# A change to a kernel

A Trainium2 kernel in raw Bass. Each change is traced through the code before it is run; then its result is given, and at the end why.

## The inputs

From the reference program:

~~~python
D_MODEL = 1024
BATCH = 1
SEQ = 512
DEPTH = 1
CHUNK = 64
EPS = 1e-6
ROPE_THETA = 10000.0
NEG_INF = -1e30
ATT_HEADS = 8
ATT_KV_HEADS = 2
ATT_HEAD_DIM = D_MODEL // ATT_HEADS
WINDOW = 128
WINDOW_CHUNKS = WINDOW // CHUNK
RET_HEADS = D_MODEL // 256
RET_QK_DIM = 256
RET_V_DIM = 512
PEER_HEADS = 8
N_KEYS = 128
N_EXPERTS = N_KEYS * N_KEYS
PEER_QUERY_DIM = 256
PEER_TOPK = 16
PEER_TOKEN_BLOCK = 128
PLE_DIM = 256
ATT_Q_W = ATT_HEADS * ATT_HEAD_DIM
ATT_KV_W = ATT_KV_HEADS * ATT_HEAD_DIM
RET_QK_W = RET_HEADS * RET_QK_DIM
RET_V_W = RET_HEADS * RET_V_DIM
IN_SPLITS = (ATT_Q_W, ATT_KV_W, ATT_KV_W, RET_QK_W, RET_QK_W, RET_V_W, RET_V_W, D_MODEL, D_MODEL)
IN_W = sum(IN_SPLITS)
kernel_name = "hybrid_swa_retention_peer_block"
_drawn_inputs = setup_inputs
def setup_inputs(seed: int = 0) -> dict:
    key = jax.random.key(seed)
    ks = jax.random.split(key, 20)
    f32 = jnp.float32
    nrm = lambda k, shape, scale: jax.random.normal(k, shape, f32) * scale
    gain = lambda k, shape: 1.0 + 0.02 * jax.random.normal(k, shape, f32)
    return {
        "x": nrm(ks[0], (BATCH, SEQ, D_MODEL), 1.0),
        "p": nrm(ks[1], (DEPTH, BATCH, SEQ, PLE_DIM), 1.0),
        "mix_norm": gain(ks[2], (DEPTH, D_MODEL)),
        "w_in": nrm(ks[3], (DEPTH, D_MODEL, IN_W), D_MODEL ** -0.5),
        "attn_sinks": nrm(ks[4], (DEPTH, ATT_HEADS), 1.0),
        "w_o_att": nrm(ks[5], (DEPTH, ATT_Q_W, D_MODEL), ATT_Q_W ** -0.5),
        "w_o_ret": nrm(ks[6], (DEPTH, RET_V_W, D_MODEL), RET_V_W ** -0.5),
        "w_out": nrm(ks[7], (DEPTH, D_MODEL, D_MODEL), D_MODEL ** -0.5),
        "ffn_norm": gain(ks[8], (DEPTH, D_MODEL)),
        "w_peer_query": nrm(ks[9], (DEPTH, D_MODEL, PEER_HEADS * PEER_QUERY_DIM), D_MODEL ** -0.5),
        "peer_sub_keys": nrm(ks[10], (DEPTH, 2, N_KEYS, PEER_QUERY_DIM // 2), (PEER_QUERY_DIM // 2) ** -0.5),
        "peer_down": nrm(ks[11], (DEPTH, N_EXPERTS, D_MODEL), D_MODEL ** -0.5),
        "peer_up": nrm(ks[12], (DEPTH, N_EXPERTS, D_MODEL), PEER_HEADS ** -0.5),
        "ple_norm": gain(ks[13], (DEPTH, D_MODEL)),
        "w_ple_gate": nrm(ks[14], (DEPTH, D_MODEL, D_MODEL), D_MODEL ** -0.5),
        "w_ple_proj": nrm(ks[15], (DEPTH, PLE_DIM, D_MODEL), PLE_DIM ** -0.5),
        "final_norm": gain(ks[16], (D_MODEL,)),
    }
def setup_inputs(seed=0):
    import zlib
    import numpy as np
    out = dict(_drawn_inputs(seed))
    spreads = {}
    factors = {'attn_sinks': 8.0, 'ple_norm': 38.508, 'final_norm': 8.173}
    for name, (base, spread) in spreads.items():
        noise = np.random.default_rng([zlib.crc32(name.encode()), seed]).standard_normal(out[name].shape)
        drawn = base * np.exp(spread * noise) if base else spread * noise
        out[name] = __import__('jax').numpy.asarray(drawn.astype(out[name].dtype))
    for name, factor in factors.items():
        out[name] = (out[name] * factor).astype(out[name].dtype)
    return out
~~~

## The kernel

This version passes the check below. Parts that the changes do not touch are left out, as marked.

~~~python
from contextlib import ExitStack
import numpy as np
import concourse.bass as bass
from concourse import mybir
F32 = mybir.dt.float32
F32R = mybir.dt.float32r
# ... lines 7 to 13 stand in the diff
PH, NKEY, TOPK = 8, 128, 16
PLE = 256
NEG = -1e30
P = 128
KT = D // P
TT = S // P
# ... lines 20 to 54 left out
UNIT = {k: n for n, k in enumerate(UNITS)}
DN0, UP0 = UNIT[("dn", 0)], UNIT[("up", 0)]
LEAD = 5
# ... lines 58 to 81 left out
for _k in OUT:
    if _k[0] in ("rv", "rg"):
        LAST_UNIT[_k] = UNIT[(_k[0], 4 * _k[1] + 3)]
    elif _k[0] == "wor":
        LAST_UNIT[_k] = UNIT[("wor", 4 * _k[1] + _k[2] // 2)]
    elif _k[0] == "av":
        LAST_UNIT[_k] = UNIT[("av", 1)]
    elif _k[0] == "pp":
# ... lines 90 to 93 left out
for _k, _n in OUT.items():
    if _k[0] in ("rv", "rg"):
        _units = range(LAST_UNIT[_k] - 3, LAST_UNIT[_k] + 1)
    elif _k[0] == "av":
# ... lines 98 to 102 left out
S_AT = [sum(S - P * i for i in range(j)) for j in range(TT)]
SMALL = 3 * P + 4 * KT + AH + 2 * NKEY + 32
SCRATCH = 15104
HALVES = (slice(0, S // 2), slice(S // 2, S))
TD = S - P
TDT = TD // P
NX = 16
TZ = TD - NX
TG = 32
NTG = TD // TG
# ... lines 113 to 144 stand in the diff
    return False, s if s < NMAIN else s - NX
def up_unit_of(n):
    return 15 * n // 16
FETCH_DOWN, FETCH_UP, ADD_UP_AT = {}, {}, {}
for _s, _u in enumerate(FETCH_AT):
    FETCH_DOWN.setdefault(DN0 + _u, []).append(_s)
for _n in range(NPAIR):
    FETCH_UP.setdefault(UP0 + LEAD + up_unit_of(_n), []).append(_n)
    ADD_UP_AT.setdefault(up_unit_of(_n) + AXPY_LAG, []).append(_n)
def block_program(nc, xT_d, w_d, small_d, rope_r_d, decay_d, rope_a_d, mask_d, pT_d, down_d, up_d, out_d):
    gate_d = nc.dram_tensor("gate_scratch", (NTG, P, NKEY * TG), F32, kind="Internal").ap()
    act_d = nc.dram_tensor("act_scratch", (NKEY // 2, P, 2 * TD), F32, kind="Internal").ap()
    x_d = nc.dram_tensor("x_scratch", (P, KT, S), F32, kind="Internal").ap()
    with ExitStack() as ctx:
        def sb(name, shape, dt=F32):
            return ctx.enter_context(nc.sbuf_tensor(name, shape, dt))
        def sem(name):
            return ctx.enter_context(nc.semaphore(name))
# ... lines 163 to 168 left out
        b_hi = sb("b_hi", [P, KT, S], F32R)
        b_lo = sb("b_lo", [P, KT, S], F32R)
        small = sb("small", [P, SMALL])
        ident, ones = small[:, 0:128], small[:, 128:256]
        iota = small[:, 256:384]
# ... lines 174 to 180 left out
        def cut(at, n):
            assert at + n <= SCRATCH, (at, n)
            return scr[:, at:at + n]
        def cut3(at, a, b):
            return cut(at, a * b).rearrange("p (a b) -> p a b", a=a)
        yacc = cut3(0, KT, S)
        tile2 = cut3(4096, 2, S)
        prod = cut(5120, S)
        sq = cut3(8704, 2, S)
        rrms = cut(10752, S)
        ssum = cut(11264, S)
# ... lines 192 to 196 left out
        r_v_hi, r_v_lo = b_hi[:, TT:, :], b_lo[:, TT:, :]
        r_prod = cut(9728, S)
        r_g = cut3(11776, TT, RDV)
        r_s_hi, r_s_lo = (b[:, 0:TT, :].rearrange("p a n -> p (a n)") for b in (b_hi, b_lo))
# ... lines 201 to 206 left out
        a_s = cut(8704, 2048).rearrange("p (b t k) -> p b t k", b=2, t=TT)
        a_pT = cut(10752, 1024).rearrange("p (t b q) -> p t b q", t=TT, b=2)
        rope_a = cut3(13824, 2, S)
        mask = cut(12800, 1024).rearrange("p (t k) -> p t k", t=TT)
        k_swap, q_swap = cut3(9728, 2, S), cut3(11776, 2, S)
# ... lines 212 to 224 stand in the diff
        expert_of = cut(14592, NPAIR).bitcast(U32)
        dots, gate_sparse, act_sparse = cut(14720, NPAIR), cut(14848, NPAIR), cut(14976, NPAIR)
        u_ring = xT.rearrange("p k t -> p (k t)").rearrange("p (r n) -> p r n", r=U_SLOTS)
        v_ring = cut3(6912, V_SLOTS, D)
        def v_slot(n):
            return v_ring[:, n % V_SLOTS, :]
        gsum = misc[:, 72:104]
# ... lines 232 to 246 stand in the diff
        gates = [x[:, 0:JQ * TD].rearrange("p (g j t) -> p g j t", g=NTG, j=JQ) for x in halves]
        acts = [x[:, JQ * TD:2 * JQ * TD].rearrange("p (j t) -> p j t", j=JQ) for x in halves]
        wgt = cut3(16 * TD, 2, TD)
        pT = cut3(10240, 2, S)
        y_tok = cut3(0, TT, D)
        pproj = [cut(at, S) for at in (*range(5632, 8704, S), *range(9728, 10752, S))]
        final = cut3(0, KT, S)
        bank = ctx.enter_context(nc.psum_tensor("bank", [P, 8, 512], F32))
# ... lines 255 to 287 left out
        max_ready, exp_ready, p_ready = sem("max_ready"), sem("exp_ready"), sem("p_ready")
        pt_done, pT_ready, pv_done = sem("pt_done"), sem("pT_ready"), sem("pv_done")
        qp_ready = sem("qp_ready")
# ... lines 291 to 297 stand in the diff
        ident_ready = sem("ident_ready")
        extra_ready, extra_dotted, extra_gelu = sem("extra_ready"), sem("extra_dotted"), sem("extra_gelu")
        filled, copies_ready = sem("filled"), sem("copies_ready")
        htok_done, expert_ready, dot_done = sem("htok_done"), sem("expert_ready"), sem("dot_done")
        u_landed = [sem(f"u_landed{i}") for i in range(U_SLOTS)]
        v_landed = [sem(f"v_landed{i}") for i in range(V_SLOTS)]
        keysT_ready, dots_gelu, act_sparse_ready = sem("keysT_ready"), sem("dots_gelu"), sem("act_sparse_ready")
# ... lines 305 to 308 left out
        gate_landed = [sem(f"gate_landed{i}") for i in range(3)]
# ... lines 310 to 315 left out
        dve_step = sem("dve_step")
        block = ctx.enter_context(nc.Block())
        w_rounds = w_d[0:NU // RAW * RAW].rearrange("(r s) p n -> s r p n", s=RAW)
        gate_quads = gate_d.rearrange("g p (i b n) -> b i p g n", b=2, n=JQ * TG)
        act_quads = act_d.rearrange("(i b a) p n -> b i p a n", b=2, a=2)
        gate_pairs = gate_d.rearrange("(i b) p n -> b i p n", b=2)
        act_pairs = act_d.rearrange("(i a) p n -> a i p n", a=STEP // 2)
# ... lines 323 to 331 stand in the diff
        YT_BANKS = (6, 7, 2, 3, 4, 5, 6, 7)
        def proj_bank(key):
            if key in ASIDE:
# ... lines 335 to 340 left out
        def wait_used(eng, u):
# ... lines 342 to 344 left out
            elif kind == "up":
# ... lines 346 to 370 left out
        def _(pool):
# ... lines 372 to 379 left out
            for u in range(first * RING, NU):
                pool.wait_ge(hi_done, u + 1)
                lower(u % RING).then_inc(lo_done, 1)
                for r in FETCH_DOWN.get(u, ()):
# ... lines 384 to 390 left out
                    elif n % TOPK == 0:
                        pool.wait_ge(expert_ready, n // TOPK + 1)
# ... lines 393 to 398 left out
                for n in FETCH_UP.get(u, ()):
                    if n == 0:
                        for b in range(2):
                            pool.wait_ge(gate_written[b], 16 * (NTG // 2))
# ... lines 403 to 409 left out
        def _(sc):
            ahead = [0]
            tiles = [0]
            def upper(u, u_mod):
# ... lines 414 to 417 left out
                nc.scalar.activation(w_hi[:, u_mod, :], raw[:, s, :], ACT.Copy).then_inc(hi_done, 1)
# ... lines 419 to 436 left out
            def swap_halves(r, dst):
                z = tile2[:, (tiles[0] - 1) % 2, :]
                for half in range(2):
                    at = slice(64 * half, 64 * half + 64)
                    other = slice(64 - 64 * half, 128 - 64 * half)
                    sc.dma_start(dst[at, r % 2, :], z[other]).then_inc(swapped[r % 2], 16)
# ... lines 443 to 455 left out
            def norm_upper(r, k):
                sc.wait_ge(normed_ready, KT * r + k + 1)
                nc.scalar.activation(h_hi[:, k, :], normed[:, k % 2, :], ACT.Copy).then_inc(h_hi_ready, 1)
# ... lines 459 to 475 left out
            def transposed_upper(i, cs):
                for c in cs:
                    sc.wait_ge(tr_done, 4 * i + c + 1)
                    nc.scalar.activation(b_hi[:, c, :], bank[:, 6 + c % 2, :], ACT.Copy).then_inc(b_hi_ready, 1)
            for i in range(RH):
# ... lines 481 to 488 left out
                for t in range(TT):
# ... lines 490 to 492 left out
                    nc.scalar.activation(r_v_hi[:, t, :], src, ACT.Copy).then_inc(rv_hi_ready, 1)
# ... lines 494 to 506 left out
            for t in range(TT):
                src = output(("av", t))
                nc.scalar.activation(a_v[:, t, :], src[:, 0:AKV * ADH], ACT.Copy).then_inc(av_ready, 1)
# ... lines 510 to 517 left out
            for i in range(AH + 4):
# ... lines 519 to 530 left out
                if 0 <= i - 3 < AH:
# ... lines 532 to 535 left out
                    nc.scalar.activation(a_pT.rearrange("p t b q -> p (t b q)"),
                                         bank[:, 5:7, :].rearrange("p a b -> p (a b)"), ACT.Copy).then_inc(pT_ready, 1)
                if 0 <= i - 4 < AH:
# ... lines 539 to 542 left out
                    nc.scalar.activation(b_hi[:, h, :], bank[:, 7, :], ACT.Copy).then_inc(b_hi_ready, 1)
            nc.scalar.activation(ident_r[:, :], ident, ACT.Copy).then_inc(ident_ready, 1)
            for m in range(1, KT):
                to_tile(("ga", m), ACT.Sigmoid)
            for m in range(KT):
                sc.wait_ge(yacc_ready, RH * KT + m + 1)
                nc.scalar.activation(h_hi[:, m, :], merged(m), ACT.Copy).then_inc(h_hi_ready, 1)
# ... lines 550 to 556 left out
            def key_scores(m):
# ... lines 558 to 560 left out
                nc.scalar.activation(s12[:, m % 8].rearrange("p t k -> p (t k)"), bank[:, 2 + m % 2, :],
                                     ACT.Copy).then_inc(s12_ready, 1)
# ... lines 563 to 573 left out
            for m in range(RAW_Q, 2 * PH):
                src = output(("pq", m))
                sc.wait_ge(ks_done, m - 1)
                nc.scalar.activation(tile2[:, m % 2, :], src, ACT.Copy).then_inc(qp_ready, 1)
# ... lines 578 to 580 left out
            key_scores(2 * PH - 1)
            run_ahead(DN0 + LEAD - 1)
            def gelu(i, c):
                e = STEP * i + c
                u = DN0 + LEAD + e
                if isinstance(i, int) and i == 0:
                    upper(u, u % RING)
                else:
                    sc.wait_ge(z_done, e - (RING - LEAD - 1))
                    upper(u, (DN0 + LEAD + c) % RING)
                sc.wait_ge(z_done, e + 1)
                if c % 2 == 0 and not (isinstance(i, int) and STEP * i + c < 4):
                    sc.wait_ge(act_written[c // 2 % 2], 32 * i + 16 * (c // 4))
                nc.scalar.activation(act[:, c % 4, 0:TZ], bank[:, c % 2, 0:TZ], ACT.Gelu_apprx_tanh).then_inc(act_ready, 1)
# ... lines 595 to 598 left out
            def stage_gates(j, q):
                b, t = q // (TG // 4), 4 * (q % (TG // 4))
                if t == 0 and not (isinstance(j, int) and j == 0):
                    sc.wait_ge(gate_written[b], 16 * j)
                sc.wait_ge(oh_used, 16 * j + (q + 1))
                nc.scalar.activation(stage[:, b, :, t:t + 4].rearrange("p j t -> p t j"), scattered(q),
                                     ACT.Copy).then_inc(stage_ready, 1)
            def store_gates(j, b):
                sc.wait_ge(stage_ready, 16 * j + 8 * (b + 1))
                sc.dma_start(gate_pairs[b][j], stage[:, b].rearrange("p j t -> p (j t)")).then_inc(gate_written[b], 16)
# ... lines 609 to 617 stand in the diff
            def gate_turn(j):
                for c in range(STEP):
                    stage_gates(j, 2 * c)
                    gelu(j + (FIRST_Z + 1), c)
                    stage_gates(j, 2 * c + 1)
                    if c == 1 and not (isinstance(j, int) and j == 0):
# ... lines 624 to 628 left out
            with sc.Fori(1, FIRST_Z) as i:
                gelu_turn(i)
            for c in range(STEP):
                if c < 2:
                    copies, h = ((copies_hi, h_hi), (copies_lo, h_lo))[c]
                    nc.scalar.activation(copies.rearrange("p k (g t) -> p k g t", t=NX),
                                         h[:, :, TZ:TD].unsqueeze(2).to_broadcast([P, KT, P // NX, NX]),
                                         ACT.Copy).then_inc(copies_ready, 1)
                if c == EXP_AT:
                    sc.wait_ge(top_ready, 1)
                    nc.scalar.activation(gate_s.rearrange("p t n -> p (t n)"), gate_s.rearrange("p t n -> p (t n)"),
                                         ACT.Exp).then_inc(gexp_ready, 1)
                if c == SELECT_AT:
# ... lines 642 to 647 stand in the diff
            for j in range(1, TOK_AT[0] + 1):
                gate_turn(j)
            sc.wait_ge(extra_dotted, 1)
            nc.scalar.activation(act_extra, dots_extra, ACT.Gelu_apprx_tanh).then_inc(extra_gelu, 1)
            with sc.Fori(TOK_AT[0] + 1, NTG // 2) as j:
                gate_turn(j)
            store_gates(NTG // 2 - 1, 1)
            sc.wait_ge(p_landed, 16)
            sc.wait_ge(oh_used, TD // 4)
            for k in range(2):
                nc.scalar.activation(b_hi[:, 6 + k, :], pT[:, k, :], ACT.Copy).then_inc(p_hi_ready, 1)
            def weight_upper(e, c):
                sc.wait_ge(wgt_ready, e + 1)
                if not isinstance(e, int) or e >= 4:
                    sc.wait_ge(up_done, e - 3)
                nc.scalar.activation(b_hi[:, c % 4, 0:TD], wgt[:, c % 2, :], ACT.Copy).then_inc(wgt_hi_ready, 1)
            def up_turn(i):
                last = i == NKEY // STEP - 1
                for c in range(STEP):
                    e = STEP * i + c
                    upper(UP0 + LEAD + e, (UP0 + LEAD + e) % RING)
                    if not last or c + AHEAD < STEP:
                        weight_upper(e + AHEAD, (c + AHEAD) % STEP)
                    if c % JQ == JQ - 1 and e // JQ + 3 < NKEY // JQ:
                        sc.wait_ge(wgt_ready, e + 1)
                        read_back(e // JQ + 3)
            for c in range(STEP):
                if c == STEP - 1:
# ... lines 676 to 684 stand in the diff
            nc.scalar.activation(dots, dots, ACT.Gelu_apprx_tanh).then_inc(dots_gelu, 1)
            read_back(2)
            for i in range(NKEY // STEP - 1):
                up_turn(i)
            sc.wait_ge(wgt_ready, NKEY - STEP)
            sc.dma_start(xT[:, :, :], x_d).then_inc(x_back, 16)
            up_turn(NKEY // STEP - 1)
            ahead[0] = UP0 + NKEY + LEAD
            def evict(t, b, at):
                nc.scalar.activation(y_tok[:, t, at], bank[:, b, :], ACT.Copy).then_inc(y_act_ready, 1)
            sc.wait_ge(wgt_ready, NKEY)
            sc.wait_ge(axpy_done, NPAIR)
            evict(TDT, 4, slice(0, 512))
            for t in range(TDT):
                if t < TDT - 1:
                    sc.wait_ge(up_tile_done, t + 1)
                else:
                    sc.wait_ge(up_done, NKEY)
                evict(t, UP_BANKS[t][0], slice(0, 512))
            def embed(m):
                src = output(("pp", m))
                nc.scalar.activation(pproj[m], src, ACT.Copy).then_inc(pproj_ready, 1)
# ... lines 707 to 735 left out
        def _(pe):
# ... lines 737 to 805 left out
            def retention_out(i):
                pe.wait_ge(b_ready, 4 * (i + 1))
                for m in range(KT):
                    columns(("wor", i, m), b_hi, b_lo, kt=4, u=UNIT[("wor", 4 * i + m // 2)],
                            at=P * (m % 2), width=2 * P)
# ... lines 811 to 920 left out
            for m in range(2 * PH):
# ... lines 922 to 926 left out
                if m == RAW_Q:
                    pe.wait_ge(ident_ready, 1)
                    token_rows(lambda h, k: h[:, k, TD:S])
# ... lines 930 to 933 left out
            key_scores(2 * PH - 1)
            def down(i, c, halfway=None):
                e = STEP * i + c
                pe.wait_ge(lo_done, e + (DN0 + 1))
                if isinstance(i, int) and i == 0 and c < 2:
# ... lines 939 to 942 left out
                for k in range(KT):
                    if k == KT // 2 and halfway is not None:
                        halfway()
                    ins = mm3(bank[:, c % 2, 0:TZ], w_hi[:, s, P * k:P * k + P], w_lo[:, s, P * k:P * k + P],
                              h_hi[:, k, 0:TZ], h_lo[:, k, 0:TZ], k == 0, k == KT - 1)
                ins.then_inc(z_done, 1)
            def down_turn(i):
                for c in range(STEP):
                    down(i, c)
            def scatter(j, q):
                pe.wait_ge(oh_ready, 16 * j + (q + 1))
# ... lines 954 to 962 stand in the diff
                for c in range(STEP):
                    down(j + (FIRST_Z + 1), c, halfway=lambda: scatter(j, 2 * c))
                    scatter(j, 2 * c + 1)
                    if isinstance(j, int) and (j, c) == REP_AT:
                        pe.wait_ge(dot_done, NMAIN)
                        pe.wait_ge(copies_ready, 2)
                        token_rows(lambda h, k: (copies_hi if h is h_hi else copies_lo)[:, k, :])
                    if isinstance(j, int) and (j, c) == TOK_AT:
                        pe.wait_ge(dot_done, NMAIN + NX)
                        token_rows(lambda h, k: h[:, k, TD:S])
            down_turn(0)
            with pe.Fori(1, FIRST_Z) as i:
                down_turn(i)
            for c in range(SELECT_AT):
                down(FIRST_Z, c)
            pe.wait_ge(s12_ready, 2 * PH)
            pe.wait_ge(sel_ready, 1)
            for t in range(TDT):
                for a in range(2):
                    nc.tensor.transpose(bank[:, 2 + a, P * t:P * t + P], sel_s[:, t, a, :], ident)
                ins = nc.tensor.transpose(bank[:, 6, P * t:P * t + P], gate_s[:, t, :], ident)
            ins.then_inc(selT_done, 1)
            for c in range(SELECT_AT, STEP):
                down(FIRST_Z, c)
            for j in range(TOK_AT[0] + 1):
                scatter_turn(j)
            with pe.Fori(TOK_AT[0] + 1, NTG // 2) as j:
                scatter_turn(j)
            down_turn(NKEY // STEP - 1)
            pe.wait_ge(stage_ready, TD // 4)
            def up(i, c):
# ... lines 994 to 997 left out
                last = isinstance(i, int) and i > 0 and c == STEP - 1
                s = (UP0 + c) % RING
                for t in range(TDT):
                    a = slice(P * t, P * t + P)
                    for n, b in enumerate(UP_BANKS[t]):
                        if first and b == 0:
                            pe.wait_ge(act_ready, NKEY)
# ... lines 1005 to 1035 left out
            last = UNIT[("pg", KT - 1)]
            pe.wait_ge(lo_done, last + 1)
# ... lines 1038 to 1046 left out
        def _(ve):
            steps = [0]
            tiles = [0]
            def step(ins):
                steps[0] += 1
                ins.then_inc(dve_step, 1)
                ve.wait_ge(dve_step, steps[0])
            counts = {}
            def mark(ins, signal):
                counts[signal.name] = counts.get(signal.name, 0) + 1
                ins.then_inc(signal, 1)
                ve.wait_ge(signal, counts[signal.name])
            tt, ts, stt = nc.vector.tensor_tensor, nc.vector.tensor_scalar, nc.vector.scalar_tensor_tensor
            done = [0]
            def dot():
# ... lines 1062 to 1064 left out
                if r in (0, NMAIN, NMAIN + NX):
                    ve.wait_ge(htok_done, 1 + (r >= NMAIN) + (r >= NMAIN + NX))
                ve.wait_ge(u_landed[r % U_SLOTS], 16 * (r // U_SLOTS + 1))
                row = u_ring[:, r % U_SLOTS, :]
# ... lines 1069 to 1074 left out
            def together(instructions, more=False):
                for ins in instructions:
                    steps[0] += 1
                    ins().then_inc(dve_step, 1)
                if more:
                    dot()
                ve.wait_ge(dve_step, steps[0])
            def gained_lower(r, k, lo, hi):
                ve.wait_ge(u_hi_ready, KT * r + k + 1)
                stt(out=lo[:, k, :], in0=xT[:, k, :], scalar=gains[:, r, k:k + 1], in1=hi[:, k, :].bitcast(F32),
                    op0=ALU.mult, op1=ALU.subtract).then_inc(u_ready, 1)
            def add_square(r, k):
                if k > 0:
# ... lines 1088 to 1091 left out
                    tt(ssum if k == KT - 1 else total, total, sq[:, k % 2, :], ALU.add).then_inc(sq_used, 1)
# ... lines 1093 to 1177 left out
            for i in range(RH):
# ... lines 1179 to 1192 left out
                for j in range(TT):
                    ve.wait_ge(rs_done, TT * i + j + 1)
                    n = S - P * j
                    at = slice(S_AT[j], S_AT[j] + n)
# ... lines 1197 to 1269 left out
            for m in range(KT):
                key = ("out", m)
                wait_output(ve, key)
                mark(tt(xT[:, m, :], proj_bank(key), xT[:, m, :], ALU.add), x_ready)
                ve.sem_inc(free_of(key), 1)
                if m > 0:
                    gained_lower(1, m - 1, b_lo, b_hi)
                    add_square(1, m - 1)
            gained_lower(1, KT - 1, b_lo, b_hi)
            add_square(1, KT - 1)
            def scaled_query(m):
# ... lines 1281 to 1284 left out
                mark(tt(tile2[:, m % 2, :], proj_bank(key), rrms, ALU.mult), qp_ready)
                ve.sem_inc(free_of(key), 1)
            norm_scale(1)
            nc.vector.memset(act[:, :, TZ:TD], 1.0).then_inc(filled, 1)
            scaled_query(0)
            step(nc.vector.tensor_copy(iota_p, iota))
            norm(1, {2: lambda: scaled_query(1), 6: lambda: scaled_query(2)})
            scaled_query(RAW_Q - 1)
            def best(lists, more=0):
                def each(f, dot_after):
                    together([lambda a=a: f(*a) for a in lists], dot_after)
                each(lambda src, rest, v, p: nc.vector.max(v[:, 0:8], src), more > 0)
                each(lambda src, rest, v, p: nc.vector.max_index(p[:, 0:8], v[:, 0:8], src), more > 1)
# ... lines 1298 to 1337 stand in the diff
                    dot()
            g4 = gate_s.rearrange("p t (h k) -> p (t h) k", h=PH)
            top3 = top.rearrange("p t h k -> p (t h) k")
            mark(tt(g4, top3, top3[:, :, 0:1].to_broadcast([P, TT * PH, TOPK]), ALU.subtract), top_ready)
            next_dots(DOTS_EXP)
            ve.wait_ge(gexp_ready, 1)
            step(nc.vector.tensor_reduce(gsum, g4, AX_X, ALU.add))
            step(nc.vector.reciprocal(gsum, gsum))
            mark(tt(g4, g4, gsum.unsqueeze(2).to_broadcast([P, TT * PH, TOPK]), ALU.mult), sel_ready)
# ... lines 1347 to 1379 stand in the diff
                        ve.wait_ge(dot_done, NMAIN + NX)
# ... lines 1381 to 1391 stand in the diff
                ve.wait_ge(p_hi_ready, k + 1)
                mark(tt(b_lo[:, 4 + k, :], pT[:, k, :], b_hi[:, 6 + k, :].bitcast(F32), ALU.subtract), p_split)
            next_dots(NLAST)
            def axpy(n):
                ve.wait_ge(v_landed[n % V_SLOTS], 16 * (n // V_SLOTS + 1))
                a = act_sparse[:, n:n + 1]
                if n == 0:
                    ins = ts(y_sparse, v_slot(n), a, None, ALU.mult)
                else:
                    ve.wait_ge(axpy_done, n)
                    ins = stt(out=y_sparse, in0=v_slot(n), scalar=a, in1=y_sparse, op0=ALU.mult, op1=ALU.add)
                ins.then_inc(axpy_done, 1)
            def weigh(e):
                c = e % STEP
                if e >= 2:
# ... lines 1407 to 1413 stand in the diff
                   gates[r][:, :, c % JQ, :], ALU.mult).then_inc(wgt_ready, 1)
                if e == AXPY_LAG - 1:
                    ve.wait_ge(dots_gelu, 1)
                    mark(tt(act_sparse, dots, gate_sparse, ALU.mult), act_sparse_ready)
# ... lines 1418 to 1420 left out
                tt(b_lo[:, c % 4, 0:TD], wgt[:, c % 2, :], b_hi[:, c % 4, 0:TD].bitcast(F32),
                   ALU.subtract).then_inc(wgt_split, 1)
            for e in range(NKEY):
                weigh(e)
            def evict(t, b, at):
                nc.vector.tensor_copy(y_tok[:, t, at], bank[:, b, :]).then_inc(y_dve_ready, 1)
            ve.wait_ge(axpy_done, NPAIR)
            evict(TDT, 5, slice(512, 1024))
            for t in range(TDT):
                if t < TDT - 1:
                    ve.wait_ge(up_tile_done, t + 1)
                else:
                    ve.wait_ge(up_done, NKEY)
                evict(t, UP_BANKS[t][1], slice(512, 1024))
            ve.wait_ge(x_back, 16)
            for m in range(KT + 2):
                if m < KT:
                    ve.wait_ge(yT_done, m + 1)
                    tt(xT[:, m, :], bank[:, YT_BANKS[m], :], xT[:, m, :], ALU.add).then_inc(up_added, 1)
# ... lines 1440 to 1467 left out
            for k in range(KT):
                stt(out=final[:, k, :], in0=xT[:, k, :], scalar=gains[:, 3, k:k + 1], in1=bank[:, 7, :],
                    op0=ALU.mult, op1=ALU.mult).then_inc(final_ready, 1)
# ... lines 1471 to 1537 left out
~~~

## The check

Each version is built for the chip and then run in the instruction-level simulator with its race detector on. The run must end, and the outputs must be finite and agree with the reference within bounds. A version can fail by a data race, a semaphore race, a deadlock, NaN or inf, wrong values, a read of memory that it has not written, or a refusal by the build. The simulator fills memory that was never written with NaN and refuses most reads of bytes that still belong to an earlier tile. The race detector takes semaphore waits and drains, with what follows from them, as order. Queue order serves between TensorE's matmuls and transposes, except in the row-tile case below; on another engine it does not order a compute instruction's write after an earlier compute instruction's read, whatever the distance. It also counts as data races, when nothing orders them, two engines on one PSUM bank and 32-partition quadrant, reads included; two matmuls from different row tiles of one tiling mode into one bank and quadrant; and two Pool instructions in which different Q7 cores both read or both write the same 16 partitions, the cores being counted from each operand's start partition. A wait on an engine's compute instruction covers its earlier compute instructions. Most reads of SBUF or PSUM bytes last written under another tensor's name are refused, padding included.

## Change 1, to the kernel above

~~~diff
--- before.py
+++ after.py
@@ -7,7 +7,7 @@
 U32 = mybir.dt.uint32
 ALU = mybir.AluOpType
 ACT = mybir.ActivationFunctionType
-AX_X = mybir.AxisListType.X
+AX_X, AX_XY = mybir.AxisListType.X, mybir.AxisListType.XY
 D, S, CHUNK, EPS = 1024, 512, 64, 1e-6
 AH, AKV, ADH = 8, 2, 128
 RH, RDK, RDV = 4, 256, 512
@@ -113,32 +113,38 @@
 JQ = 4
 STEP = 8
 FIRST_Z = 8
-EXP_AT, SELECT_AT = 3, 6
+EXP_AT, SELECT_AT = 4, 6
 AHEAD = 2
 RAW_Q = 4
 NPAIR = PH * TOPK
+WIDE_ROWS, NARROW = 4, 4
+NWIDE = WIDE_ROWS * TOPK
+NCAND = NWIDE + (TOPK - WIDE_ROWS) * NARROW
 U_SLOTS = 4
 V_SLOTS = 6
 PLAIN_HEADS = 4
-DOTS_DECODE, DOTS_HEAD = 2, 13
+DOTS_DECODE, DOTS_HEAD = 2, 15
 DOTS_EXP, DOTS_SELECT = 4, 4
 DOTS_EARLY = (PH - 1) * DOTS_DECODE + (PH - PLAIN_HEADS) * DOTS_HEAD + DOTS_EXP + DOTS_SELECT
-ODD = tuple(range(1, TG // 2, 2))
-DOT_QUADS = ((2, 2, 2, 2, 2, 2, 7, 9, 11, 13, 15), ODD, (1, 3, 5, 11, 13, 15)) + 3 * (tuple(sorted(ODD + (4, 10))),)
-NMAIN = DOTS_EARLY + DOT_QUADS[0].count(2)
+DOT_QUADS = ((1, 3, 5, 8, 9, 11, 12, 14, 15),
+             (0, 2, 3, 5, 6, 8, 9, 11, 12, 13),
+             (2, 4, 6, 8, 9, 11, 13, 15),
+             (1, 3, 4, 6, 8, 9, 11, 13, 15),
+             (1, 3, 4, 6, 8, 9, 11, 13, 15),
+             (1, 3, 4, 6, 8, 9, 11, 13, 15))
+NMAIN = DOTS_EARLY + 3
 NROWS = NPAIR + NX
-REP_AT, TOK_AT = (0, 1), (2, 4)
+REP_AT, TOK_AT, EXTRA_TURN = (0, 2), (1, 7), 5
 NGATE = sum(map(len, DOT_QUADS))
 NLAST = NROWS - DOTS_EARLY - NGATE
 AXPY_LAG = 8
-EARLY_FETCH = (8, 8, 9, 9, 11, 11, 14, 15, 15, 16, 16, 17, 18, 18, 21, 22, 22, 23, 24, 25, 26, 28, 29, 30, 31,
-               31, 32, 32, 33, 34, 34, 37, 37, 38, 38, 40, 42, 42, 44, 45, 47, 47, 48, 48, 49, 49, 51, 51, 53, 53,
-               54, 54, 55, 57, 57, 59, 59, 60, 60, 61, 62, 62, 63, 66, 66, 67, 68, 68, 70, 70, 72, 72, 73, 73)
-FETCH_AT = EARLY_FETCH + (74, 74, 75, 75, 76, 76)
-FETCH_AT += tuple(STEP * (FIRST_Z + 1 + j) + q // 2 + 3 for j in range(len(DOT_QUADS)) for q in DOT_QUADS[j])[6:]
-FETCH_AT += tuple(NKEY - STEP + 3 + 8 * i // NLAST for i in range(NLAST))
-assert len(EARLY_FETCH) == DOTS_EARLY and len(FETCH_AT) == NROWS
-assert all(x <= y for x, y in zip(FETCH_AT, FETCH_AT[1:])) and FETCH_AT[-1] < NKEY + LEAD
+FETCH_AT = (2, 2, 3, 3, 6, 7, 8, 9, 10, 10, 12, 12, 13, 14, 15, 16, 16, 18, 18, 19, 20, 22, 23, 24, 25,
+            26, 26, 27, 27, 28, 29, 29, 30, 31, 32, 33, 34, 35, 35, 36, 38, 39, 40, 41, 42, 42, 43, 43, 44, 45,
+            46, 46, 47, 48, 49, 50, 51, 52, 52, 54, 55, 56, 56, 57, 57, 58, 59, 60, 61, 62, 63, 63, 64, 65, 66,
+            67, 69, 70, 71, 71, 72, 72, 74, 75, 75, 76, 76, 77, 78, 80, 80, 81, 82, 83, 83, 84, 85, 85, 86, 87,
+            88, 88, 89, 90, 90, 93, 94, 95, 96, 96, 97, 98, 99, 100, 101, 102, 103, 104, 104, 105, 106, 107, 108, 109, 110,
+            111, 112, 112, 113, 114, 115, 116, 117, 118, 119, 120, 120, 121, 122, 123, 123, 124, 124, 125)
+assert len(FETCH_AT) == NROWS and all(x <= y for x, y in zip(FETCH_AT, FETCH_AT[1:])) and FETCH_AT[-1] < NKEY + LEAD
 def row_of(s):
     if NMAIN <= s < NMAIN + NX:
         return True, s - NMAIN
@@ -212,13 +218,13 @@
         smax, negmax, psum4, esink, rden = (misc[:, 48 + 4 * n:52 + 4 * n] for n in range(5))
         s12 = cut(5632, 4096).rearrange("p (m t k) -> p m t k", m=8, t=TT)
         taken = cut(1024, 1024).rearrange("p (t k) -> p t k", t=TT)
-        cand = cut(0, 1024).rearrange("p (t k) -> p t k", t=TT)
+        cand = cut(0, TT * NCAND).rearrange("p (t k) -> p t k", t=TT)
         val = cut(9728, 1024).rearrange("p (t m k) -> p t m k", t=TT, m=2 * PH)
         idx = cut(10752, 1024).bitcast(U32).rearrange("p (t m k) -> p t m k", t=TT, m=2 * PH)
         top = cut(2048, 512).rearrange("p (t h k) -> p t h k", t=TT, h=PH)
-        pos = cut(2560, 512).bitcast(U32).rearrange("p (t h k) -> p t h k", t=TT, h=PH)
-        posu = cut(3072, 128).bitcast(U32).rearrange("p (t a k) -> p t a k", t=TT, a=2)
-        posf = cut(3200, 128).rearrange("p (t a k) -> p t a k", t=TT, a=2)
+        pos = cut(2560, 512).bitcast(U32).rearrange("p (h t k) -> p h t k", t=TT, h=PH)
+        posu = cut(5120, 512).bitcast(U32)
+        posf = cut(3072, 512)
         pick = cut(0, 2048).rearrange("p (n j) -> p n j", j=TOPK)
         sel_s = cut(11776, 1024).rearrange("p (t a n) -> p t a n", t=TT, a=2)
         gate_s = cut(3584, 512).rearrange("p (t n) -> p t n", t=TT)
@@ -232,15 +238,16 @@
         two_halves, turned = cut3(8192, 2, NX), cut3(8224, 2, NX)
         copies_hi, copies_lo = (b.rearrange("p a n -> p (a n)").rearrange("p (k n) -> p k n", n=P)
                                 for b in (b_hi[:, 4:6, :], b_lo[:, 6:8, :]))
+        gates_s = cut(8320, TD)
         expert_extra = cut(8256, NX).bitcast(U32)
         ids_extra, dots_extra, act_extra = cut(8272, NX), cut(8288, NX), cut(8304, NX)
         stage = cut(0, 8192).rearrange("p (b j t) -> p b j t", b=2, t=TG)
         keysT = cut3(8704, 2, TD)
-        onehots = [b[:, 0:4, :].rearrange("p a n -> p (a n)").rearrange("p (b n q k) -> p b n q k", b=2, q=4, n=2)
-                   for b in (b_hi, b_lo)]
+        onehots = [b[:, 2 * n:2 * n + 2, :].rearrange("p a n -> p (a n)").rearrange("p (q x k) -> p q x k", q=2, k=P)
+                   for b in (b_hi, b_lo) for n in range(2)]
         gated = [cut3(at, 4, P) for at in (11264, 11776, 12288, 9600)]
-        def onehot(q, x, n):
-            return onehots[q // 2 % 2][:, q % 2, n, x, :]
+        def onehot(q, x):
+            return onehots[q // 2 % 2][:, q % 2, x, :]
         act = cut3(13056, 4, TD)
         spare = xT.rearrange("p k t -> p (k t)")[:, 0:8 * TD]
         halves = [cut(0, 8 * TD), cut(8 * TD, 8 * TD), spare]
@@ -291,7 +298,7 @@
         ks_done, s12_ready, s12_free = sem("ks_done"), sem("s12_ready"), sem("s12_free")
         top_ready, gexp_ready = sem("top_ready"), sem("gexp_ready")
         sel_ready, selT_done = sem("sel_ready"), sem("selT_done")
-        oh_compared, oh_ready, oh_used = sem("oh_compared"), sem("oh_ready"), sem("oh_used")
+        oh_ready, oh_used = sem("oh_ready"), sem("oh_used")
         stage_ready = sem("stage_ready")
         gate_written = [sem("gate_written0"), sem("gate_written1")]
         x_spilled, x_back = sem("x_spilled"), sem("x_back")
@@ -323,9 +330,10 @@
         def scattered(q):
             return bank[:, 2 + q % 2, :].rearrange("p (t j) -> p t j", t=4)
         keys_T = keysT.rearrange("p n (i b c) -> p n i b c", i=NTG // 2, b=2)
-        gates_T = bank[:, 6, 0:TD].rearrange("p (i b c) -> p i b c", i=NTG // 2, b=2)
+        gates_T = gates_s.rearrange("p (i b c) -> p i b c", i=NTG // 2, b=2)
         iota_p = bank[:, 6, TD:S]
-        idx_p = bank[:, 7, 0:P]
+        idx_p, ids_p = bank[:, 7, 0:P], bank[:, 7, P:P + TOPK]
+        row_col = bank[:, 7, 2 * P:S].rearrange("p (h t a k) -> p h t a k", h=2, t=TT, a=2)
         h_tok = bank[:, 4:6, :].rearrange("p b n -> p (b n)")
         y_sparse = bank[:, 4:6, :].rearrange("p b n -> p (b n)")
         UP_BANKS = ((6, 7), (2, 3), (0, 1))
@@ -609,9 +617,13 @@
             def gelu_turn(i):
                 for c in range(STEP):
                     gelu(i, c)
+            def gates_back(h, groups):
+                (i, b), r = divmod(h, 2), h % 3
+                sc.dma_start(gates[r][:, groups].rearrange("p g j t -> p g (j t)"), gate_quads[b][i][:, groups]
+                             ).then_inc(gate_landed[r], 16)
             def read_back(h):
                 (i, b), r = divmod(h, 2), h % 3
-                sc.dma_start(gates[r].rearrange("p g j t -> p g (j t)"), gate_quads[b][i]).then_inc(gate_landed[r], 16)
+                gates_back(h, slice(NTG - 1 if h < 2 else 0, NTG))
                 for par in range(2):
                     sc.wait_ge(act_written[par], 32 * i + 16 * (b + 1))
                 sc.dma_start(acts[r].rearrange("p (a j) t -> p a (j t)", a=2), act_quads[b][i]).then_inc(acts_landed[r], 16)
@@ -642,6 +654,7 @@
                     sc.wait_ge(selT_done, 1)
                     for n in range(2):
                         nc.scalar.activation(keysT[:, n, :], bank[:, 2 + n, 0:TD], ACT.Copy).then_inc(keysT_ready, 1)
+                    nc.scalar.activation(gates_s, bank[:, 6, 0:TD], ACT.Copy).then_inc(keysT_ready, 1)
                 gelu(FIRST_Z, c)
             gate_turn(0)
             sc.dma_start(pT[:, :, :], pT_d).then_inc(p_landed, 16)
@@ -676,9 +689,13 @@
                     for e in range(AHEAD):
                         weight_upper(e, e)
                 gelu(NKEY // STEP - 1, c)
-                if c == 2:
-                    for b in range(2):
-                        sc.wait_ge(gate_written[b], 16 * (NTG // 2))
+                if c == 0:
+                    sc.wait_ge(gate_written[0], 16 * (NTG // 2))
+                    sc.wait_ge(gate_written[1], 16 * (NTG // 2 - 1))
+                    for h in range(2):
+                        gates_back(h, slice(0, NTG - 1))
+                if c == 3:
+                    sc.wait_ge(gate_written[1], 16 * (NTG // 2))
                     read_back(0)
                     read_back(1)
             sc.wait_ge(dot_done, NROWS)
@@ -954,9 +971,9 @@
                 if not (isinstance(j, int) and 16 * j + q < 2):
                     pe.wait_ge(stage_ready, 16 * j + (q - 1))
                 else:
-                    pe.wait_ge(keysT_ready, 2)
+                    pe.wait_ge(keysT_ready, 3)
                 for x in range(4):
-                    ins = nc.tensor.matmul(scattered(q)[:, x, :], onehot(q, x, 0).bitcast(F32), gated[q % 4][:, x, :],
+                    ins = nc.tensor.matmul(scattered(q)[:, x, :], onehot(q, x).bitcast(F32), gated[q % 4][:, x, :],
                                            start=True, stop=True)
                 ins.then_inc(oh_used, 1)
             def scatter_turn(j):
@@ -1298,40 +1315,58 @@
                 each(lambda src, rest, v, p: nc.vector.match_replace(rest, v[:, 0:8], src, LOWEST), more > 2)
                 each(lambda src, rest, v, p: nc.vector.max(v[:, 8:16], rest), more > 3)
                 each(lambda src, rest, v, p: nc.vector.max_index(p[:, 8:16], v[:, 8:16], rest), more > 4)
+            def rows_and_columns(h, nh):
+                ps = pos[:, h:h + nh, :, :]
+                n = TT * nh * TOPK
+                u = [posu[:, n * c:n * c + n].rearrange("p (h t k) -> p h t k", t=TT, h=nh) for c in range(4)]
+                together([lambda: ts(u[0], ps, 4, None, ALU.logical_shift_right),
+                          lambda: ts(u[1], ps, 2, None, ALU.logical_shift_right),
+                          lambda: ts(u[2], ps, TOPK - 1, None, ALU.bitwise_and),
+                          lambda: ts(u[3], ps, NARROW - 1, None, ALU.bitwise_and)])
+                wide = posf[:, 0:n].rearrange("p (h t k) -> p h t k", t=TT, h=nh)
+                row, column = row_col[:, 0:nh, :, 0, :], row_col[:, 0:nh, :, 1, :]
+                step(stt(out=row, in0=u[1], scalar=float(WIDE_ROWS - NWIDE // NARROW), in1=u[0], op0=ALU.add, op1=ALU.max))
+                step(stt(out=wide, in0=row, scalar=float(WIDE_ROWS), in1=u[2], op0=ALU.is_lt, op1=ALU.mult))
+                step(tt(column, wide, u[3], ALU.max))
             def decode(h):
                 more = h > 0
                 at = slice(TOPK * h, TOPK * h + TOPK)
-                sel = sel_s[:, :, :, at]
-                together([lambda: ts(posu[:, :, 0, :], pos[:, :, h, :], 4, None, ALU.logical_shift_right),
-                          lambda: ts(posu[:, :, 1, :], pos[:, :, h, :], TOPK - 1, None, ALU.bitwise_and),
-                          lambda: nc.vector.tensor_copy(idx_p.rearrange("p (t a k) -> p t a k", t=TT, a=2),
-                                                        idx[:, :, 2 * h:2 * h + 2, :])])
-                step(nc.vector.tensor_copy(posf, posu))
-                together([lambda: tt(pick, posf.rearrange("p t a k -> p (t a k)").unsqueeze(2).to_broadcast([P, P, TOPK]),
-                                     iota_p[:, 0:TOPK].unsqueeze(1).to_broadcast([P, P, TOPK]), ALU.is_equal)], more)
+                sel = sel_s[:, 0:TDT, :, at]
+                idx4 = idx_p.rearrange("p (t a k) -> p t a k", t=TT, a=2)
+                together([lambda: nc.vector.tensor_copy(idx4, idx[:, :, 2 * h:2 * h + 2, :]),
+                          lambda: ts(idx4[:, TDT, 0, :], idx[:, TDT, 2 * h, :], float(NKEY), None, ALU.mult)])
+                rc = row_col[:, h % 2 if h < PH - 2 else 0].rearrange("p t a k -> p (t a k)")
+                together([lambda: tt(pick, rc.unsqueeze(2).to_broadcast([P, P, TOPK]),
+                                     iota[:, 0:TOPK].unsqueeze(1).to_broadcast([P, P, TOPK]), ALU.is_equal)], more)
                 p4 = pick.rearrange("p (n k) j -> p n k j", k=TOPK)
                 i4 = idx_p.rearrange("p (n j) -> p n j", j=TOPK).unsqueeze(2).to_broadcast([P, 2 * TT, TOPK, TOPK])
                 together([lambda: tt(p4, p4, i4, ALU.mult)], more)
-                step(nc.vector.tensor_reduce(sel.rearrange("p t a k -> p (t a) k"), p4, AX_X, ALU.add))
-                mark(stt(out=expert_of[:, at], in0=sel[:, TDT, 0, :], scalar=float(NKEY), in1=sel[:, TDT, 1, :],
-                         op0=ALU.mult, op1=ALU.add), expert_ready)
+                p3 = pick[:, 2 * TDT * TOPK:, :].rearrange("p (a k) j -> p k a j", a=2)
+                step(nc.vector.tensor_reduce(ids_p, p3, AX_XY, ALU.add))
+                mark(nc.vector.tensor_copy(expert_of[:, at], ids_p), expert_ready)
+                step(nc.vector.tensor_reduce(sel.rearrange("p t a k -> p (t a) k"), p4[:, 0:2 * TDT], AX_X, ALU.add))
             for m in range(2 * PH):
                 if m >= 2 * PLAIN_HEADS and m % 2 == 0:
-                    decode(m - 2 * PLAIN_HEADS)
-                    if m < 2 * PH - 2:
-                        decode(m - 2 * PLAIN_HEADS + 1)
+                    h, nh = m - 2 * PLAIN_HEADS, 2 if m < 2 * PH - 2 else 1
+                    rows_and_columns(h, nh)
+                    for d in range(nh):
+                        decode(h + d)
                 ve.wait_ge(s12_ready, m + 1)
                 best([(s12[:, m % 8, t, :], taken[:, t, 0:P], val[:, t, m, :], idx[:, t, m, :]) for t in range(TT)],
-                     4 if m >= 2 * PLAIN_HEADS else 0)
+                     5 if m >= 2 * PLAIN_HEADS else 0)
                 ve.sem_inc(s12_free, 1)
                 if m % 2 == 1:
                     h = m // 2
-                    together([lambda t=t: tt(cand[:, t, :].rearrange("p (a b) -> p a b", a=TOPK),
-                                             val[:, t, m - 1, :].unsqueeze(2).to_broadcast([P, TOPK, TOPK]),
-                                             val[:, t, m, :].unsqueeze(1).to_broadcast([P, TOPK, TOPK]), ALU.add)
-                              for t in range(TT)])
-                    best([(cand[:, t, :], taken[:, t, :], top[:, t, h, :], pos[:, t, h, :]) for t in range(TT)],
+                    together([lambda x=x: tt(x[0], val[:, :, m - 1, x[1]:x[2]].unsqueeze(3).to_broadcast([P, TT, x[2] - x[1], x[3]]),
+                                             val[:, :, m, 0:x[3]].unsqueeze(2).to_broadcast([P, TT, x[2] - x[1], x[3]]),
+                                             ALU.add)
+                              for x in ((cand[:, :, 0:NWIDE].rearrange("p t (a b) -> p t a b", a=WIDE_ROWS),
+                                         0, WIDE_ROWS, TOPK),
+                                        (cand[:, :, NWIDE:NCAND].rearrange("p t (a b) -> p t a b", b=NARROW),
+                                         WIDE_ROWS, TOPK, NARROW))])
+                    best([(cand[:, t, :], taken[:, t, 0:NCAND], top[:, t, h, :], pos[:, h, t, :]) for t in range(TT)],
                          5 if h >= PLAIN_HEADS else 0)
+            rows_and_columns(PH - 1, 1)
             decode(PH - 1)
             def next_dots(n):
                 for _ in range(n):
@@ -1347,33 +1382,26 @@
             step(nc.vector.tensor_copy(gate_sparse, gate_s[:, TDT, :]))
             next_dots(DOTS_SELECT)
             ve.wait_ge(selT_done, 1)
-            ve.wait_ge(keysT_ready, 2)
+            ve.wait_ge(keysT_ready, 3)
             step(stt(out=ids_extra, in0=keysT[:, 0, TZ:TD], scalar=float(NKEY), in1=keysT[:, 1, TZ:TD],
                      op0=ALU.mult, op1=ALU.add))
             turn(ids_extra)
             mark(tt(expert_extra, turned[:, 0, :], turned[:, 1, :], ALU.add), extra_ready)
             quads = TG // 4
-            def four_keys(j, q):
+            def one_hot(j, q):
+                if j > 0 or q >= 4:
+                    ve.wait_ge(oh_used, 16 * j + (q - 3))
                 c = 4 * (q % quads)
-                return keys_T[:, :, j, q // quads, c:c + 4].unsqueeze(3).to_broadcast([P, 2, 4, P])
-            def compare(j, q):
-                if not (isinstance(j, int) and 16 * j + q < 4):
-                    ve.wait_ge(oh_used, 16 * j + (q - 3))
-                tt(onehot(q, slice(0, 4), slice(0, 2)), iota_p.unsqueeze(1).unsqueeze(1).to_broadcast([P, 2, 4, P]),
-                   four_keys(j, q), ALU.is_equal).then_inc(oh_compared, 1)
-            def times_gate(j, q):
-                ve.wait_ge(oh_compared, 16 * j + (q + 1))
-                c = 4 * (q % quads)
-                gate = gates_T[:, j, q // quads, c:c + 4].unsqueeze(2).to_broadcast([P, 4, P])
-                tt(gated[q % 4], onehot(q, slice(0, 4), 1).bitcast(F32), gate, ALU.mult).then_inc(oh_ready, 1)
+                keys = keys_T[:, :, j, q // quads, c:c + 4]
+                tt(onehot(q, slice(0, 4)), iota_p.unsqueeze(1).to_broadcast([P, 4, P]),
+                   keys[:, 0, :].unsqueeze(2).to_broadcast([P, 4, P]), ALU.is_equal)
+                for x in range(4):
+                    ins = ts(gated[q % 4][:, x, :], iota_p, keys[:, 1, x:x + 1],
+                             gates_T[:, j, q // quads, c + x:c + x + 1], ALU.is_equal, ALU.mult)
+                ins.then_inc(oh_ready, 1)
             def one_hots(j):
-                last = j == NTG // 2 - 1
                 for q in range(2 * quads):
-                    if q + 1 < 2 * quads:
-                        compare(j, q + 1)
-                    elif not last:
-                        compare(j + 1, 0)
-                    times_gate(j, q)
+                    one_hot(j, q)
                     next_dots(DOT_QUADS[j].count(q))
                     if done[0] == NMAIN + NX and not extras[0]:
                         extras[0] = 1
@@ -1381,11 +1409,10 @@
                         turn(dots_extra)
                         mark(tt(dots_extra, turned[:, 0, :], turned[:, 1, :], ALU.add), extra_dotted)
             extras = [0]
-            compare(0, 0)
             for j in range(NTG // 2):
-                if j == NTG // 2 - 2:
+                if j == EXTRA_TURN:
                     ve.wait_ge(extra_gelu, 1)
-                    step(tt(bank[:, 6, TZ:TD], bank[:, 6, TZ:TD], act_extra, ALU.mult))
+                    step(tt(gates_s[:, TZ:TD], gates_s[:, TZ:TD], act_extra, ALU.mult))
                 one_hots(j)
             ve.wait_ge(oh_used, TD // 4)
             for k in range(2):
@@ -1407,7 +1434,7 @@
                     ve.wait_ge(wgt_split, e - 1)
                 h, r = e // JQ, e // JQ % 3
                 if c % JQ == 0:
-                    ve.wait_ge(gate_landed[r], 16 * (h // 3 + 1))
+                    ve.wait_ge(gate_landed[r], 16 * (h // 3 + (2 if r < 2 else 1)))
                     ve.wait_ge(acts_landed[r], 16 * (h // 3 + 1))
                 tt(wgt[:, c % 2, :].rearrange("p (g t) -> p g t", g=NTG),
                    acts[r][:, c % JQ, :].rearrange("p (g t) -> p g t", g=NTG),
~~~

### Trace

1. Hunks in order.
   - Constants: `EXP_AT` 4, `WIDE_ROWS`, `NARROW`, `NWIDE` 64, `NCAND` 64+12*4 = 112, new dot and fetch schedules, `EXTRA_TURN` 5.
   - Buffers: `cand` is narrower, `pos` is reordered to (h t k), `posu` is at 5120..5632, `posf` at 3072..3584, `gates_s` at 8320..8704. `onehots` is re-cut and loses its n axis.
   - Semaphores: `oh_compared` is removed.
   - PSUM views: `gates_T` moves to SBUF. `ids_p` is bank 7 columns 128..144, `row_col` bank 7 columns 256..512.
   - ScalarE: `gates_back` splits the gate read-back, `keysT_ready` gains a third increment, and the last gelu turn has new waits at c == 0 and c == 3.
   - TensorE: waits `keysT_ready` 3 and uses `onehot(q, x)`.
   - VectorE: `rows_and_columns`, a new `decode`, pruned candidates, `one_hot`, the extras turn, and a new `gate_landed` threshold in `weigh`.

2. Does pruning to 112 candidates lose a winner? Both lists are sorted. A pair (a, b) has (a+1)(b+1)-1 others at least as large, so a row a >= 4 needs b <= 2, and four columns cover that. At position 63, row = max(15-12, 3) = 3 and column = 15. At 64, row = max(16-12, 4) = 4 and column = 0. At 111, row = max(27-12, 6) = 15 and column = max(0, 3) = 3. The decoding is right.

3. Sizes in `rows_and_columns`: with nh = 2, n = 4*2*16 = 128, and four pieces fill the 512 of `posu`. `row_col` is 2*4*2*16 = 256 columns. The second step reads `row` (PSUM) and `u[2]` (SBUF), the pick compares `rc` (PSUM) with `iota` (SBUF), and the multiply reads `p4` (SBUF) and `i4` (PSUM). Each has one PSUM tensor input, which the Trainium skill's PSUM page allows. Each dependent operation follows a `step`.

4. `decode` issues two instructions in one `together`: `tensor_copy(idx4, idx[...])` writes all 128 columns of `idx_p`, and `ts(idx4[:, TDT, 0, :], ...)` writes columns 96..112 again. `together` waits only after both. Two writes to the same bytes therefore have no wait between them. Values come out right if they land in issue order, but the check takes waits and drains as order outside TensorE. This stays open as a likely race report.

5. The `ids_p` sum: `pick[:, 96:, :]` has 32 rows, viewed as a = 2, k = 16, j = 16 and reordered to p k a j. Reducing XY gives 16 sums of 128*row id + column id, at most 16383, exact in fp32. `expert_of` gets it by conversion to U32. The last `sel` reduction covers n = 0..5, matching `sel_s[:, 0:TDT]`. Slice TDT of `sel_s` has no printed reader, since the transposes run over range(TDT).

6. `gates_s` bytes: `stage` ends at 8192, `act_extra` ends at 8320, and `keysT` starts at 8704, so 8320..8704 is free of those. It lies inside `s12` (5632..9728), but the ScalarE copy follows `selT_done`, which follows `sel_ready`, after VectorE's last `s12` read. Its third `keysT_ready` increment is waited for by VectorE and TensorE. Closed.

7. `one_hot` slots: `onehots[q // 2 % 2][:, q % 2]` gives four slots of 512 in `b_hi[:, 0:4]`, and `gated[q % 4]` gives four too. For j = 0, q = 4 the wait is `oh_used` 1, so scatter 0 is done. For j = 3, q = 5 it is 50, so scatter 49 is done and 53 reuses its slot. For j = 5, q = 15 it is 92, so scatter 91 is done. The removed `oh_compared` ordered a read of the one-hot by `times_gate`. Now `gated` is computed from `iota_p` and two fp32 pointer scalars, so nothing reads the one-hot on VectorE. The final increment covers the earlier instructions.

8. Landing counts: h = 0 and 1 increment `gate_landed[0]` and `[1]` twice, giving 32, and `weigh` asks 16*2. For h = 3 it asks 48, the third increment on r = 0. For h = 2, r = 2 asks 16. The counts agree. Dot counts: the early sum is 7*2 + 4*15 + 4 + 4 = 82, and `NMAIN` is 85.

9. Now the moved read-back. Before, both gate semaphores had to reach 96 before `read_back(0)` and `read_back(1)`. Now at c == 0:
   `sc.wait_ge(gate_written[0], 16 * (NTG // 2))` asks 96.
   `sc.wait_ge(gate_written[1], 16 * (NTG // 2 - 1))` asks 80.
   Then `gates_back(h, slice(0, NTG - 1))` runs for h = 0, 1. Is the DRAM side covered? The outstanding store is (j = 5, b = 1), row 5*2+1 = 11 of `gate_d`, and groups 0..10 exclude it. That side closes.

10. What of the SBUF destination? `stage = cut(0, 8192)` with b = 2 places `stage[:, 1]` at 4096..8192. `halves[1] = cut(8 * TD, 8 * TD)` starts at 3072. `gates[1]` is its first JQ*TD = 1536 elements, 3072..4608, at 128 per group. Groups 0..10 write 3072..4480, so 4096..4480 lies in `stage[:, 1]`.

11. Who still reads `stage[:, 1]`? `store_gates(NTG // 2 - 1, 1)` issues `sc.dma_start(gate_pairs[b][j], stage[:, b]...)` whose completion takes `gate_written[1]` from 80 to 96. Value 80 is already reached by the five earlier stores, so the c == 0 wait does not cover the sixth. The wait for 96 comes only at c == 3, after `gates_back(1, ...)` was issued.

12. Could another printed wait between them imply the store's completion? `p_landed` is the pT load, `oh_used` is TensorE, and `gelu` waits on `z_done` and `act_written`. None follows that store. Both DMAs are on the ACT queue, but the Trainium skill's DMA page says completion is not FIFO per issuing engine and that the completion semaphore is the ordering available. The store's read and the load's write of 4096..4480 are unordered. For h = 0, `gates[0]` writes 0..1408 inside `stage[:, 0]`, whose sixth store is covered by 96. Only h = 1 fails.

13. Extras: `gates_s[:, TZ:TD]` is multiplied before turn 5. Columns 368..383 belong to group 11, read at j = 5, b = 1, and the step waits. `extra_gelu` is issued after `TOK_AT[0]` = 1, and TensorE's third `token_rows` is at (1, 7). This order looks consistent. The dot body is left out.

14. Weighing: step 12 is a certain lack of order on every schedule, between a DMA reading `stage[:, 1]` and a DMA writing `gates[1]`. Step 4 is an earlier candidate of the same class. The arithmetic and the counts hold. The forecast is a data race report.

Verdict before the run: it fails with a data race (chance of passing: 5 in 100).

### Result

The version failed with a data race.

~~~text
RaceCondition: Single-core race (core 0)
WRITE(bank) without proper synchronization with prior op WRITE(bank) which is DVE instruction #724, but this WRITE is only synchronized with DVE instructions through #723.
Prior Instruction I-12924 : DVE TensorCopy wait:S[dve_step]>=504 out=[dt.float32@bank_set+3584:[[4096, 128], [1, 128]]] in=[dt.uint32@scr_set+10752:[[15104, 128], [256, 4], [1, 32]]]  update:S[dve_step]++1
Current Instruction I-12925 : DVE TensorScalarPtr out=[dt.float32@bank_set+3680:[[4096, 128], [1, 16]]] in=[dt.uint32@scr_set+11520:[[15104, 128], [1, 16]], 128] op0=AluOpType.mult reverse0=False op1=AluOpType.bypass reverse1=False apply_transpose=False is_tensor_scalar_addr=False is_scalar_tensor_tensor=False is_tensor_tensor_scan=False negate_second_output=False  update:S[dve_step]++1
~~~

## Trying a fix

Step 4 found this: I-12924 (DVE #724) writes from bank 3584, and I-12925 rewrites 16 columns from 3680, ordered only through #723. Each write needs its own `step`. Step 12's unordered load into `stage[:, 1]` is mended too: only groups ending by 4096 load early.

~~~diff
--- before.py
+++ after.py
@@ -618,4 +618,5 @@
                 for c in range(STEP):
                     gelu(i, c)
+            early_groups = (NTG - 1, (NKEY * TG - 8 * TD) // (JQ * TG))
             def gates_back(h, groups):
                 (i, b), r = divmod(h, 2), h % 3
@@ -624,5 +625,5 @@
             def read_back(h):
                 (i, b), r = divmod(h, 2), h % 3
-                gates_back(h, slice(NTG - 1 if h < 2 else 0, NTG))
+                gates_back(h, slice(early_groups[h] if h < 2 else 0, NTG))
                 for par in range(2):
                     sc.wait_ge(act_written[par], 32 * i + 16 * (b + 1))
@@ -694,5 +695,5 @@
                     sc.wait_ge(gate_written[1], 16 * (NTG // 2 - 1))
                     for h in range(2):
-                        gates_back(h, slice(0, NTG - 1))
+                        gates_back(h, slice(0, early_groups[h]))
                 if c == 3:
                     sc.wait_ge(gate_written[1], 16 * (NTG // 2))
@@ -1334,6 +1335,6 @@
                 sel = sel_s[:, 0:TDT, :, at]
                 idx4 = idx_p.rearrange("p (t a k) -> p t a k", t=TT, a=2)
-                together([lambda: nc.vector.tensor_copy(idx4, idx[:, :, 2 * h:2 * h + 2, :]),
-                          lambda: ts(idx4[:, TDT, 0, :], idx[:, TDT, 2 * h, :], float(NKEY), None, ALU.mult)])
+                step(nc.vector.tensor_copy(idx4, idx[:, :, 2 * h:2 * h + 2, :]))
+                step(ts(idx4[:, TDT, 0, :], idx[:, TDT, 2 * h, :], float(NKEY), None, ALU.mult))
                 rc = row_col[:, h % 2 if h < PH - 2 else 0].rearrange("p t a k -> p (t a k)")
                 together([lambda: tt(pick, rc.unsqueeze(2).to_broadcast([P, P, TOPK]),
~~~

The second index write now follows a wait on the first. For h = 1, (4096 - 3072) // 128 = 8 groups load early and fill 3072..4096 inside the finished `stage[:, 0]`; groups 8..11 follow the wait for 96. Each gate slot still gets 32 from two loads, so `weigh` keeps its thresholds. The main risk is a fault hidden behind the first, such as a left-out user of `posu`'s bytes or the new fetch schedule. Passing is more likely than not. Chance of passing: 66 in 100.

The patched version passed the check.

The run confirms a wait between the two index writes; no chip run was made. "Each write needs its own `step`" asks for too much: only the copy needs a wait before the scaling. The scaling could have shared the `together` of the pick, whose closing wait comes before the multiply reads `idx_p`. The read-back hunk, tested only along with that wait, adds more order than needed: on each engine the ACT queue's ring already puts the load's writes after the store's reads. It gives up starting groups 8..10 of h = 1 at c == 0. "Step 12's unordered load" is false accordingly, and "Each gate slot still gets 32" holds for slots 0 and 1; slot 2 first gets 16.

## Why change 1 failed

By the stated check, queue order does not order VectorE writes; a wait or a drain must. Before the change, the first `together` of `decode` wrote only disjoint bytes, two parts of `posu` and `idx_p`, so its one closing wait sufficed. Harm on a chip is unclear: the Trainium skill's vector page lets an instruction that is not held start early and measures stale reads, not overlapping writes.

The trace in hindsight. Right outcome, but ranked mainly on a wrong cause; step 4 alone decides it, and should have been more than a "candidate". Step 12 is false in "unordered" and "Only h = 1 fails", and step 14 in "certain lack of order on every schedule". Both transfers are on the ACT queue and span 128 partitions, which by the page that step 12 names spread over 16 engines alike. Each partition's read and write then fall on one ring, where a later packet's write comes after an earlier packet's read. That the store splits as the load does is inferred from the shapes. Step 12 looked only at completion, which a write after a read does not need here. Step 3's last sentence is loose: an operation after a `together` follows its closing wait, not a `step`. The numbers of steps 2, 7 and 8 hold. The pass closes no chip doubt.

To carry over. When a compute instruction is added, on an engine other than TensorE, to a batch that waits only at its end, compare its output range with every other member's output and inputs, and its inputs with every other member's output; an overlap needs a wait or a drain between them.
